# A change to a kernel

A Trainium2 kernel in raw Bass. Each change is traced through the code before it is run; then its result is given, and at the end why.

## The inputs

From the reference program:

~~~python
D_MODEL = 1024
BATCH = 1
SEQ = 256
DEPTH = 2
GRID_W = 64
CTX_LEN = 256
N_MIXERS = 2
N_HEADS = 16
N_KV_HEADS = 4
HEAD_DIM = D_MODEL // N_HEADS
GROUP = N_HEADS // N_KV_HEADS
Q_DIM = N_HEADS * HEAD_DIM
KV_DIM = N_KV_HEADS * HEAD_DIM
WINDOW = 128
BLOCK = 128
ROPE_THETA = 10000.0
ROPE_QUARTER = HEAD_DIM // 4
CONV_WIDTH = 3
D_FF = 2816
N_MOD = 9
RMS_EPS = 1e-6
NEG_INF = -1e30
HALF_STEP = 0.5
GROUP_WIDTH = 256
MIX_WIDTH = 4 * GROUP_WIDTH
Q_BLOCK = 128
EPS = 1e-6
A_HEADS = 4
A_HEAD_DIM = 64
IDX_HEADS = 8
IDX_DIM = 32
TOPK_MAX = 256
REL_BUCKETS = 32
REL_MAX_DIST = 128
B_HEADS = 4
B_KEY_DIM = 32
B_VAL_DIM = 64
B_GATE_RANK = 16
B_GATE_TAU = 16.0
B_CHUNK = 64
C_CHANNELS = 256
C_KERNEL = 31
D_HEADS = 4
D_Q_RANK = 256
D_KV_RANK = 128
D_NOPE = 64
D_ROPE = 32
D_V = 64
D_QK = D_NOPE + D_ROPE
IN_WIDTH = sum(IN_WIDTHS)
_drawn_inputs = setup_inputs
def setup_inputs(seed=0):
    out = dict(first_inputs(seed))
    for name, value in second_inputs(seed + 1).items():
        if name != "x":
            out[name + "_2"] = value
    return out
def setup_inputs(seed=0):
    import zlib
    import numpy as np
    out = dict(_drawn_inputs(seed))
    spreads = {}
    factors = {'attn_sink': 8.0,
     'a_q_norm_2': 8.0,
     'a_k_norm_2': 8.0,
     'b_gate_bias_2': 3.088,
     'b_out_norm_2': 3.081,
     'd_qa_norm_2': 8.0,
     'd_kva_norm_2': 4.753,
     'd_q_norm_2': 8.0,
     'd_k_norm_2': 8.0,
     'rel_bias_2': 2.851}
    for name, (base, spread) in spreads.items():
        noise = np.random.default_rng([zlib.crc32(name.encode()), seed]).standard_normal(out[name].shape)
        drawn = base * np.exp(spread * noise) if base else spread * noise
        out[name] = __import__('jax').numpy.asarray(drawn.astype(out[name].dtype))
    for name, factor in factors.items():
        out[name] = (out[name] * factor).astype(out[name].dtype)
    return out
~~~

## The kernel

This version passes the check below. Parts that the changes do not touch are left out, as marked.

~~~python
from contextlib import ExitStack
import numpy as np
import concourse.bass as bass
from concourse import mybir
F32 = mybir.dt.float32
F32R = mybir.dt.float32r
U32 = mybir.dt.uint32
ACT = mybir.ActivationFunctionType
ALU = mybir.AluOpType
AXX = mybir.AxisListType.X
P = 128
D = 1024
DC = D // P
T = 256
TT = T // P
DFF = 2816
FC = DFF // P
RING = 4
EPS = 1e-6
NMOD = 9
# ... lines 21 to 25 left out
SM, I_Q, C_A, C_G, D_Q, D_KV = 0, 1, 3, 5, 7, 9
# ... lines 27 to 40 left out
LEAD = 4
MODS = 36
STEPS = dict(gu=[(k,) for k in range(1, 16)],
             cin=[(1,), (3,), (4,), (5,), (6, 7), (8,), (10,), (11,)],
# ... lines 45 to 52 left out
def make_first():
    stages, weights, mod_pos, mod_unit = [], [], {}, {}
    at = dict(dense=0, pos=0, ffn=0, hid=0, conv=0, chain=1, post=0, wide=0)
# ... lines 56 to 58 left out
    def stage(kind, v, units, chain=None):
# ... lines 60 to 72 left out
        for m, (s, p) in enumerate(MOD_AT):
            if s == n:
                mod_pos[at["pos"] + p] = m + 4
                mod_unit[m + 4] = at["dense"] + (3 if kind == "cin" else 2) * (p + 1)
        weights.extend(units)
        at["dense"] += len(units)
        at["pos"] += POSITIONS[kind]
        if kind == "gu":
            at["ffn"] += 1
            at["hid"] += FC
        elif kind == "cin":
            at["hid"] += DC
            at["conv"] += 1
        stages.append(c)
    def ffn(v, name, chain):
        b = source[name]
        stage("gu", v, range(b, b + 2 * FC), chain)
        stage("dn", v, range(b + 2 * FC, b + 3 * FC))
    def conv(v, chain):
        b = source["conv"]
        stage("cin", v, range(b, b + 3 * DC), chain)
# ... lines 94 to 100 left out
    ffn(0, "ffn10", (1, (0, 2), (1, 0)))
    ffn(1, "ffn10", (0, (1, 0), (1, 1)))
    b = source["attn"]
    stage("qkv", 0, range(b, b + 12), (1, (1, 0), (1, 1)))
# ... lines 105 to 110 stand in the diff
             hid=REACHED["hid"], h=0, early_n=0)
    def add(kind, **k):
        plan.append((kind, dict(c) | k))
    def pre2(coef, update, early=True):
        add("pre2", coef=coef, update=update, early=early)
# ... lines 116 to 119 left out
    def gu(N, shift=False):
        add("gu", N=N, shift=shift)
        c["unit"] += 2 * FC
        c["ffn"] += 1
        c["fin"] += 1
        c["hid"] += FC
    def out(N, nk):
        add("out", N=N, nk=nk)
        c["unit"] += nk
        c["out"] += 1
    def post(N, coef, shift=False):
        add("post", N=N, coef=coef, shift=shift)
# ... lines 132 to 134 left out
    add("attn")
# ... lines 136 to 139 left out
    gu(T, shift=True)
    out(T, FC)
    post(T, (1, 2))
    for l in range(2):
        for part in range(3):
            if (l, part) == (0, 0):
                pre2((2, 0), None)
            if part != 1:
                gu(T)
                out(T, FC)
            else:
                add("mix", l=l)
# ... lines 152 to 154 left out
            weight = 1.0 if part == 1 else 0.5
            if (l, part) == (1, 2):
                add("add", weight=weight)
                c["x"] += DC
            else:
                c["x"] += DC
                pre2((2 + l + (part == 2), (part + 1) % 3), weight, part != 0)
# ... lines 162 to 164 left out
VEC = {}
def vec_columns():
    at = 0
    for name, n in [("g1", 12 * DC), ("g2", 6 * DC), ("convw", 3 * DC), ("bmod", 2 * NMOD * DC), ("sink", 16)] + [
            (f"{name}{l}", n) for l in range(2) for name, n in
            [("aq", 1), ("ak", 1), ("bg", 1), ("bo", 1), ("cw", 62), ("cb", 2), ("cn", 2), ("dqa", 2), ("dkva", 1),
             ("dq", 2), ("dk", 2)]]:
        VEC[name] = at
# ... lines 173 to 179 stand in the diff
            return ctx.enter_context(nc.sbuf_tensor(name, shape, dt))
        sems = {}
        def S(name):
            if name not in sems:
                sems[name] = es.enter_context(nc.semaphore(name))
            return sems[name]
# ... lines 186 to 191 left out
        w_hi = sb("w_hi", [P, RING, D], F32R)
        gt = sb("gt", [P, 2, 2 * T])
        ut = sb("ut", [P, 2, 2 * T])
        sq = sb("sq", [P, 2, 2 * T])
# ... lines 196 to 199 left out
        vec = sb("vec", [P, vecs.shape[1]])
        cv = sb("cv", [P, DC, 2])
        MOD = sb("MOD", [P, 2, NMOD * DC, 2])
        CA = sb("CA", [P, 2, 3, DC, 2])
        CG = sb("CG", [P, 2, 3, DC, 2])
        epsc = sb("epsc", [P, 1])
        zc = sb("zc", [P, 1])
        spare = sb("spare", [P, 1])
# ... lines 208 to 213 left out
        raw = sb("raw", [P, RING, D])
        w_lo = sb("w_lo", [P, RING, D], F32R)
# ... lines 216 to 221 left out
        hc = sq[:, :, T:2 * T]
# ... lines 223 to 227 left out
        with ExitStack() as c1:
            u_hi = sb("u_hi", [P, FC, T], F32R, c1)
            u_lo = sb("u_lo", [P, FC, T], F32R, c1)
            cu = sb("cu", [P, 2, T + 2], F32, c1)
            cy = sb("cy", [P, 2, T], F32, c1)
# ... lines 233 to 239 stand in the diff
            sb("norm_pad", [P, DC, 2 * T], F32, c1)
            gy = sb("gy", [P, DC, 2 * T], F32, c1)
            sb("sums_pad", [P, 3 * DC, T], F32, c1)
            sqe = sb("sqe", [P, DC, T], F32, c1)
        with ExitStack() as c1:
            sb("bias_pad", [P, 2 * FC * T + 2 * (T + 2) + 2 * T + DC * T], F32, c1)
# ... lines 246 to 249 left out
        with ExitStack() as c1:
# ... lines 251 to 254 left out
            atab = sb("atab", [P, attabs.shape[1]], F32, c1)
# ... lines 256 to 266 left out
        with ExitStack() as c1:
            Z = sb("Z", [P, N_IN + 2, T], F32, c1)
# ... lines 269 to 277 left out
            with ExitStack() as c2:
# ... lines 279 to 283 left out
                AT = sb("AT", [P, 4, T], F32, c2)
                kdT = sb("kdT", [P, TT, P], F32, c2)
                VB = sb("VB", [P, TT, 2 * P], F32, c2)
                ST = Z[:, C_A:C_A + 3, :]
            with ExitStack() as c2:
# ... lines 289 to 292 left out
                LG = sb("LG", [P, 2, 4, T], F32, c2)
# ... lines 294 to 337 left out
        def mod_tile(m, q):
            return headraw[:, 4 * m + q, :] if m < 3 else modraw[:, q, :]
# ... lines 340 to 345 left out
        def mod_block(pe, m):
            if m == 4:
                pe.wait_ge(S("init"), 2)
            elif m >= 5:
                pe.wait_ge(S("coef_ready"), m)
            pe.wait_ge(S(f"mod_landed{m % 4}"), 64 * (m // 4 + 1))
# ... lines 352 to 355 left out
            mm.then_inc(S("mod_summed"), 1)
        def mod_evacuate(act, m):
            act.wait_ge(S("mod_summed"), m + 1)
# ... lines 359 to 361 left out
        def mod_turn(pe, m):
            pe.wait_ge(S("mod_evac"), m + 1)
            if 2 <= m < 4:
                pe.wait_ge(S("coef_ready"), m - 1)
# ... lines 366 to 371 stand in the diff
            dve.wait_ge(S("mod_turned"), m + 1)
            halves_of = mod_turned(m).rearrange("p (c a h r) -> p a c h r", c=2, a=2, h=2)[:, :, :, :, 0:2]
            target = MOD[:, :, :, :].rearrange("p l n v -> p (l n) v")[:, 4 * m:4 * m + 4, :].rearrange(
                "p (h c) v -> p c h v", c=2)
            b = VEC["bmod"] + 4 * m
            bias = vec[:, b:b + 4].rearrange("p (h c) -> p c h", c=2).unsqueeze(3).broadcast_to([P, 2, 2, 2])
            dve.tensor_tensor(target, halves_of[:, 0], bias, ALU.add).then_inc(S("mod_added"), 1)
            dve.wait_ge(S("mod_added"), 2 * m + 1)
            ins = dve.tensor_tensor(target, target, halves_of[:, 1], ALU.add)
            ins.then_inc(S("mod_added"), 1)
            dve.wait_ge(S("mod_added"), 2 * m + 2)
            g = VEC["g1"] + (l * 6 + 2 * part) * DC
            at = j * DC
            for v in range(2):
                if m % 2 == 1 and j % 3 == 1:
                    ins = dve.scalar_tensor_tensor(CA[:, l, part, :, v], MOD[:, l, at:at + DC, v], 1.0,
                                                   vec[:, g:g + DC], ALU.add, ALU.mult)
                elif m % 2 == 1 and j % 3 == 2:
                    ins = dve.scalar_tensor_tensor(CG[:, l, part, :, v], MOD[:, l, at:at + DC, v],
                                                   1.0 if part == 1 else 0.5, vec[:, g + DC:g + 2 * DC],
                                                   ALU.mult, ALU.mult)
                elif v == 1:
                    ins = dve.memset(spare[:, 0:1], 0.0)
            ins.then_inc(S("coef_ready"), 1)
        def y_at(d):
            return ps[:, 2 + d // 2, T * (d % 2):T * (d % 2 + 1)]
        def in_first(pe, d, psum, v, h=None, done="unit_done"):
            s = d % RING
            r = slice(T * v, T * (v + 1))
# ... lines 401 to 407 left out
            mm.then_inc(S(done), 1)
# ... lines 409 to 421 left out
        def coef(c, t, v):
            l, part = c
            if l < 2:
                return CA[:, l, part, t, v:v + 1], MOD[:, l, 3 * part * DC + t, v:v + 1]
            at = VEC["g2"] + ((l - 2) * 3 + part) * DC + t
            return vec[:, at:at + 1], zc[:, 0:1]
# ... lines 428 to 430 left out
        def _(sp):
            def load(d):
                if d >= RING:
                    sp.wait_ge(S("lo_ready"), d - (RING - 1))
                sp.dma_start(raw[:, d % RING, :], wst[WEIGHTS[d]]).then_inc(S(f"raw_landed{d % RING}"), 16)
            def load_mod(m, q):
# ... lines 437 to 442 stand in the diff
                if m == 2:
                    load(0)
# ... lines 445 to 454 stand in the diff
            shift = WEIGHTS[start] - start
            with sp.Fori(start // 4, UNITS // 4) as i:
                for s in range(RING):
                    sp.wait_ge(S("lo_ready"), 4 * i + (s - 3))
                    sp.dma_start(raw[:, s, :], wst[4 * i + (s + shift)]).then_inc(S(f"raw_landed{s}"), 16)
            for d in range(UNITS // 4 * 4, UNITS):
                load(d)
            sp.wait_ge(S("x_ready"), NX)
            sp.dma_start(out, xT[:, :, 0:T]).then_inc(S("stored"), 16)
            sp.wait_ge(S("stored"), 16)
        @block.tensor
        def _(pe):
            def chain_pe(ch, step):
# ... lines 468 to 478 left out
                elif step == 10:
# ... lines 480 to 485 left out
                    else:
                        for t in range(DC):
                            pe.wait_ge(S("pre_sq"), 2 * q + t // 4 + 1)
                            mm = pe.matmul(ps[:, 6, 0:T], ones, sqc[:, t, :], start=(t == 0), stop=(t == DC - 1))
# ... lines 490 to 498 stand in the diff
                        chain_pe(c["chain"], step)
            def bias_row(h):
                if h == 0:
                    pe.wait_ge(S("rbb_ready"), 1)
# ... lines 503 to 505 left out
            def head_pe():
                pe.wait_ge(S("cv_ready"), 2)
                mod_block(pe, 0)
                pe.wait_ge(S("c_loaded"), 32)
# ... lines 510 to 516 left out
            def first_gu_pe(c):
                d, v, hid = c["dense"], c["v"], c["hid"]
                for k in range(FC):
# ... lines 520 to 524 left out
            def first_out_pe(c):
                d, nk, hid = c["dense"], c["nk"], c["hid"]
# ... lines 527 to 537 left out
            def first_conv_pe(c):
                d, v, hid, done = c["dense"], c["v"], c["hid"], DC * c["conv"]
                for n in range(DC):
                    if n >= 1:
                        pe.wait_ge(S("cu_ready"), done + n)
# ... lines 543 to 699 left out
            def mix_pe(c):
# ... lines 701 to 738 left out
                def level(v):
# ... lines 740 to 746 left out
                    for h in range(4):
                        r = slice(32 * h, 32 * h + 32)
                        for t in range(TT):
                            at = slice(P * t, P * (t + 1))
# ... lines 751 to 971 left out
        def _(act):
# ... lines 973 to 978 left out
            def square(c, N, n, src):
                if DC * c["norm"] + n - 1 > 0:
                    act.wait_ge(S("ss_done"), DC * c["norm"] + n - 1)
                act.activation(sq[:, n % 2, 0:N], src, ACT.Square).then_inc(S("sq_ready"), 1)
# ... lines 983 to 998 left out
            def chain_act(ch, step):
# ... lines 1000 to 1008 left out
                elif step == 4 and post:
                    act.wait_ge(S("post_ss"), r + 1)
                    act.wait_ge(S("pre_rstd"), q)
                    act.activation(rt[:, 0:T], ps[:, 6, 0:T], ACT.Sqrt, bias=epsc[:, 0:1],
                                   scale=1.0 / D).then_inc(S("post_rt"), 1)
# ... lines 1014 to 1023 left out
                elif step == 11:
# ... lines 1025 to 1029 left out
                    act.activation(rt[:, 0:T], ps[:, 6, 0:T], ACT.Sqrt, bias=epsc[:, 0:1],
                                   scale=1.0 / D).then_inc(S("pre_rt"), 1)
                elif step in (13, 14):
                    n = step - 13
                    act.wait_ge(S("chain_hf"), DC + 2 * (q - 1) + n + 1)
                    act.activation(h_hi[:, 4 * n:4 * n + 4, o], tnc[:, 4 * n:4 * n + 4, :],
# ... lines 1036 to 1042 stand in the diff
                        chain_act(c["chain"], step)
            def bias_copy(h):
                act.wait_ge(S("bias_rows"), h + 1)
                act.activation(sqb[:, 2 * (h % 2) + h // 2, :], ps[:, 7, 0:384], ACT.Copy,
                               scale=8.0).then_inc(S("bias_copied"), 1)
# ... lines 1048 to 1062 left out
                    act.activation(h_hi[:, t, 0:T], tnc[:, t, :], ACT.Identity).then_inc(S("chain_hi"), 1)
                bias_copy(3)
                hi_upto(act, 4)
            def first_gu_act(c):
# ... lines 1067 to 1072 stand in the diff
                    position_act(c, k)
# ... lines 1074 to 1079 stand in the diff
            def first_conv_act(c):
                d, hid, done = c["dense"], c["hid"], DC * c["conv"]
                chain_act(c["chain"], 0)
                for n in range(DC):
                    act.wait_ge(S("unit_done"), d + 3 * n + 2)
                    act.activation(gt[:, n % 2, 0:T], ps[:, 0, 0:T], ACT.Copy).then_inc(S("cg_ready"), 1)
                    hi_upto(act, d + 3 * n + 2 + LEAD)
                    act.wait_ge(S("cu_ready"), done + n + 1)
                    if n >= 2:
                        act.wait_ge(S("gated"), hid + n - 1)
                    w = VEC["convw"] + DC + n
                    act.activation(cy[:, n % 2, :], cu[:, n % 2, 1:T + 1], ACT.Copy,
                                   scale=vec[:, w:w + 1]).then_inc(S("cy_ready"), 1)
                    hi_upto(act, d + 3 * n + 3 + LEAD)
                    position_act(c, n)
            def first_qkv_act(c):
                d = c["dense"]
                act.wait_ge(S("unit_done"), d)
                act.dma_start(atab[:, :], attabs).then_inc(S("atab_loaded"), 16)
# ... lines 1099 to 1130 left out
            def gate(c, i, j):
                act.wait_ge(S("gate_scaled"), FC * c["fin"] + 2 * i + (j + 1))
# ... lines 1133 to 1144 left out
            def post_act(c):
                N = c["N"]
                l, part = c["coef"]
                load_root()
                if c["shift"]:
                    act.wait_ge(S("coef_ready"), MODS)
                    at = 3 * (part + 1) * DC
# ... lines 1152 to 1157 left out
            def attn_act(c):
# ... lines 1159 to 1162 left out
                def exponentials(p, hf):
# ... lines 1164 to 1167 left out
                    at = 2 * (p % 2) + hf
                    act.activation(pw[:, n, :], sw[:, n, :], ACT.Exp, scale=-1.0, bias=top_w[:, p // 2, at:at + 1],
                                   accum_out=sum_w[:, p // 2, at:at + 1]).then_inc(S("w_e"), 1)
# ... lines 1171 to 1194 left out
            def mix_act(c):
# ... lines 1196 to 1198 left out
                made = [2]
                def taps(n):
                    for q in range(made[0], made[0] + n):
                        need("c_tap", 2 * KTAPS, max(q - 3, 2))
                        act.activation(tap(q), hp[:, q % 2, q // 2:q // 2 + T], ACT.Copy,
                                       scale=vec[:, VEC[f"cw{l}"] + q:VEC[f"cw{l}"] + q + 1]).then_inc(S("c_prod"), 1)
# ... lines 1205 to 1214 left out
                act.dma_start(mtab[:, :], mixtabs).then_inc(S("mtab_loaded"), 16)
                for u in range(N_UNITS):
# ... lines 1217 to 1266 left out
                    elif u == 22:
                        need("m_evac", N_IN, B_R + 2)
                        act.activation(Z[:, B_R:B_R + 2, :], Z[:, B_R:B_R + 2, :], ACT.Silu).then_inc(S("b_silu"), 1)
# ... lines 1270 to 1292 left out
                for n in range(2):
                    ins = act.activation(DPq[:, n, :], DP[:, 0, :], ACT.Copy, scale=half_rows(n))
                ins.then_inc(S("d_half"), 1)
# ... lines 1296 to 1298 left out
                def exponentials(k):
                    kc = P * (k % TT + 1)
                    need("s_nm", 4, k + 1)
                    for h in range(4):
                        p = LG[:, k % 2, pair_slot(h), 0:kc]
                        ins = act.activation(p, p, ACT.Exp, scale=-1.0, bias=top_m[:, k, h:h + 1],
                                             accum_out=sum_m[:, k, h:h + 1])
                    ins.then_inc(S("s_e"), 1)
                def turned(k):
# ... lines 1308 to 1310 left out
                    for t in range(k % TT + 1):
                        ins = act.activation(PTm[:, k % 2, t, :], ps[:, 4 + t, :], ACT.Copy)
                    ins.then_inc(S("s_pt"), 1)
# ... lines 1314 to 1327 left out
                act.activation(hc[:, :, :], hc[:, :, :], ACT.Silu).then_inc(S("c_silu"), 1)
                turned(3)
            act.dma_start(cv[:, :, :], cvec).then_inc(S("c_loaded"), 16)
            act.dma_start(tabs[:, 0:2 * P], ctabs[:, 0:2 * P]).then_inc(S("c_loaded"), 16)
            act.dma_start(xT[:, :, 0:T], xin[:, :, 0:T]).then_inc(S("x_loaded"), 16)
            act.dma_start(vec[:, :], vecs).then_inc(S("vec_loaded"), 16)
            act.dma_start(rl, relb).then_inc(S("mtab_loaded"), 16)
            act.dma_start(oh, onehot).then_inc(S("mtab_loaded"), 16)
            act.dma_start(xT[:, :, T:2 * T], xin[:, :, T:2 * T]).then_inc(S("z_loaded"), 16)
            act.dma_start(tabs[:, 2 * P:], ctabs[:, 2 * P:]).then_inc(S("small_loaded"), 16)
            act.dma_start(bupt[64:80, :, :], bup).then_inc(S("small_loaded"), 16)
            act.wait_ge(S("c_loaded"), 32)
            act.wait_ge(S("init"), 1)
            act.activation(cv[:, :, :], cv[:, :, :], ACT.Silu).then_inc(S("cv_ready"), 1)
# ... lines 1342 to 1368 left out
        def _(dve):
# ... lines 1370 to 1378 left out
            def pre2_dve(c):
                for t in range(DC + 2 if c["update"] is not None else 0):
                    if t < DC:
                        wait_y(dve, c, t)
                        dve.scalar_tensor_tensor(xT[:, t, 0:T], ps[:, out_bank(t), 0:T], c["update"], xT[:, t, 0:T],
                                                 ALU.mult, ALU.add).then_inc(S("x_ready"), 1)
# ... lines 1385 to 1409 left out
            def up_part(c, i, j, bank):
# ... lines 1411 to 1414 left out
                dve.tensor_tensor(sq[:, j, 0:T], ps[:, bank, 0:T], rstd[:, 0:T], ALU.mult).then_inc(S("up_scaled"), 1)
                dve.wait_ge(S("up_scaled"), FC * c["fin"] + 2 * i + (j + 1))
                dve.wait_ge(S("silu_done"), FC * c["ffn"] + 2 * i + (j + 1))
                dve.wait_ge(S("ulo_ready"), hid + 2 * i + (j + 1))
                if c["shift"]:
                    dve.wait_ge(S("up_shift"), 2 * i + (j + 1))
                    dve.scalar_tensor_tensor(ut[:, j, 0:T], sq[:, j, 0:T], shifts[:, j, 1:2], gt[:, j, 0:T],
                                             ALU.add, ALU.mult).then_inc(S("gated"), 1)
                else:
                    dve.tensor_tensor(ut[:, j, 0:T], gt[:, j, 0:T], sq[:, j, 0:T], ALU.mult).then_inc(S("gated"), 1)
            def tree(made, n):
                for k, w in enumerate((4, 2, 1)):
                    if k:
                        dve.wait_ge(S(made), n + k)
                    dve.tensor_tensor(sqc[:, 0:w, :], sqc[:, 0:w, :], sqc[:, w:2 * w, :], ALU.add).then_inc(S(made), 1)
            def chain_dve(ch, step):
# ... lines 1431 to 1441 left out
                elif step in (5, 6) and ch["post"] is not None:
                    n = step - 5
                    l, part = ch["post"]
                    dve.wait_ge(S("coef_ready"), 18 * l + 6 * part + 6)
# ... lines 1446 to 1451 left out
                    dve.tensor_tensor(xT[:, k, o], xT[:, k, o], gyc[:, k, :], ALU.add).then_inc(S("xadd_dve"), 1)
# ... lines 1453 to 1455 left out
                elif step in (12, 13):
                    n = step - 12
                    l, part = ch["pre"]
                    k = slice(4 * n, 4 * n + 4)
# ... lines 1460 to 1463 left out
                    dve.tensor_tensor(tnc[:, k, :], xT[:, k, o], rstd[:, 0:T].unsqueeze(1).broadcast_to([P, 4, T]),
# ... lines 1465 to 1467 left out
                    dve.wait_ge(S("coef_ready"), 18 * l + 6 * part + 4)
                    dve.wait_ge(S("chain_tn"), 2 * q + n + 1)
                    for t in range(4 * n, 4 * n + 4):
                        m = 3 * part * DC + t
                        ins = dve.tensor_scalar(tnc[:, t, :], tnc[:, t, :], CA[:, l, part, t, v:v + 1], MOD[:, l, m, v:v + 1],
                                                ALU.mult, ALU.add)
                    ins.then_inc(S("chain_hf"), 1)
                elif step in (14, 15):
                    n = step - 14
                    k = slice(4 * n, 4 * n + 4)
                    dve.wait_ge(S("chain_hi"), DC + 2 * (q - 1) + n + 1)
                    dve.tensor_tensor(h_lo[:, k, o], tnc[:, k, :], h_hi[:, k, o],
# ... lines 1480 to 1486 stand in the diff
                        chain_dve(c["chain"], step)
            def head_dve():
                chain = dict(q=0, r=0, o=0, post=None, pre=(0, 0))
                dve.wait_ge(S("mtab_loaded"), 32)
                dve.tensor_copy(rbb[:, :, :], rl.unsqueeze(2).broadcast_to([32, 4, P])).then_inc(S("rbb_ready"), 1)
# ... lines 1492 to 1500 left out
                dve.wait_ge(S("coef_ready"), 4)
                dve.wait_ge(S("chain_tn"), 2)
                for t in range(DC + 2):
                    if t < DC:
                        dve.tensor_scalar(tnc[:, t, :], tnc[:, t, :], CA[:, 0, 0, t, 0:1], MOD[:, 0, t, 0:1],
                                          ALU.mult, ALU.add).then_inc(S("chain_hf"), 1)
# ... lines 1507 to 1513 left out
            def first_gu_dve(c):
                d, hid, done = c["dense"], c["hid"], FC * c["ffn"]
                for k in range(FC):
                    dve.wait_ge(S("silu_done"), done + k + 1)
                    dve.wait_ge(S("ulo_ready"), hid + k + 1)
                    dve.tensor_tensor(ut[:, k % 2, 0:T], gt[:, k % 2, 0:T], ps[:, k % 2, T:2 * T],
# ... lines 1520 to 1531 stand in the diff
                    dve.memset(cu[:, :, 0:1], 0.0)
                    dve.memset(cu[:, :, T + 1:T + 2], 0.0).then_inc(S("cy_tap"), 1)
                    dve.wait_ge(S("cy_tap"), 1)
                for n in range(DC):
                    dve.wait_ge(S("cg_ready"), done + n + 1)
                    dve.tensor_tensor(cu[:, n % 2, 1:T + 1], gt[:, n % 2, 0:T], ps[:, 0, T:2 * T],
                                      ALU.mult).then_inc(S("cu_ready"), 1)
                    lo_upto(dve, d + 3 * n + 2 + LEAD)
                    dve.wait_ge(S("cy_ready"), done + n + 1)
                    dve.wait_ge(S("cu_ready"), done + n + 1)
                    for m, o in ((0, 0), (2, 2)):
                        w = VEC["convw"] + DC * m + n
                        dve.scalar_tensor_tensor(cy[:, n % 2, :], cu[:, n % 2, o:o + T], vec[:, w:w + 1],
                                                 cy[:, n % 2, :], ALU.mult, ALU.add).then_inc(S("cy_tap"), 1)
                        dve.wait_ge(S("cy_tap"), 2 * (done + n) + (2 if o == 0 else 3))
                    dve.wait_ge(S("unit_done"), d + 3 * n + 3)
                    dve.wait_ge(S("ulo_ready"), hid + n + 1)
# ... lines 1549 to 1554 stand in the diff
                    if n < 8:
                        lo_upto(dve, d + n + 1 + LEAD)
                    if n % 2 and n // 2 < POSITIONS["qkv"]:
                        position_dve(c, n // 2)
                    for step in QKV_DVE.get(n, ()):
# ... lines 1560 to 1568 left out
            def post_dve(c, follower):
                N = c["N"]
                l, part = c["coef"]
                if c["shift"]:
                    dve.wait_ge(S("shift_ready"), 1)
                    at = 3 * (part + 1) * DC
                    dve.tensor_tensor(h_lo[:, :, T:T + 2], MOD[:, l, at:at + DC, 0:1].broadcast_to([P, DC, 2]),
                                      h_hi[:, :, T:T + 2], ALU.subtract).then_inc(S("shift_ready"), 1)
                for t in range(DC):
                    dve.wait_ge(S("sq_ready"), DC * c["norm"] + t + 1)
                    dve.tensor_scalar(gy[:, t, 0:N], ps[:, out_bank(t), 0:N], CG[:, l, part, t, 0:1], None,
                                      ALU.mult).then_inc(S("gy_ready"), 1)
                recip(c, N)
                for t in range(DC + 3):
# ... lines 1583 to 1585 left out
                    if 1 <= t <= DC:
                        dve.wait_ge(S("yn_ready"), DC * c["post"] + t)
                        dve.tensor_tensor(xT[:, t - 1, 0:N], xT[:, t - 1, 0:N], gy[:, t - 1, 0:N],
                                          ALU.add).then_inc(S("x_ready"), 1)
                    if t >= 3:
                        low_part(follower, t - 3)
            def add_dve(c):
                for t in range(DC):
                    wait_y(dve, c, t)
                    dve.scalar_tensor_tensor(xT[:, t, 0:T], ps[:, out_bank(t), 0:T], c["weight"], xT[:, t, 0:T],
                                             ALU.mult, ALU.add).then_inc(S("x_ready"), 1)
            def attn_dve(c):
# ... lines 1598 to 1600 left out
                for n in range(5):
# ... lines 1602 to 1608 left out
                    dve.tensor_tensor(dst, rp1[:, n % 2], rp2[:, n % 2], ALU.add).then_inc(S("w_rope"), 1)
# ... lines 1610 to 1634 left out
                def divide(cc):
                    dve.wait_ge(S("w_e"), 5 * cc + 5)
                    dve.tensor_tensor(sum_w[:, cc, :], sum_w[:, cc, :], sink_w[:, cc, :], ALU.add).then_inc(S("w_own"), 1)
# ... lines 1638 to 1657 left out
            def mix_dve(c):
                b, d, l, hid = c["unit"], c["unit"], c["l"], c["hid"]
                V = lambda name, i=0: vec[:, VEC[f"{name}{l}"] + i:VEC[f"{name}{l}"] + i + 1]
# ... lines 1661 to 1663 left out
                def then(ins):
                    ins.then_inc(S("dve_step"), 1)
# ... lines 1666 to 1668 left out
                def index_add(m):
# ... lines 1670 to 1673 left out
                    for n in range(2):
# ... lines 1675 to 1678 left out
                        else:
                            dve.scalar_tensor_tensor(acc, RI(m)[:, n, 0:kc], wcol, acc, ALU.mult,
                                                     ALU.add).then_inc(S("i_a"), 1)
# ... lines 1682 to 1698 left out
                def keep_level(v):
                    need("b_lv", LEVELS + 1, v + 1)
                    need("b_at", LEVELS + 1, v) if v else need("b_zero", 1, 1)
                    if v == LEVELS:
                        mask = levm[:, v:v + 1, :].bitcast(U32).broadcast_to([P, 4, T])
                        ins = dve.copy_predicated(AT[:, :, :], mask, ps[:, 4:8, 0:T])
                    else:
# ... lines 1706 to 1708 left out
                        ins = dve.copy_predicated(later(AT[:, :, :]), mask,
                                                  ps[:, 4:8, 0:P].rearrange("p h (n s) -> p h n s", s=s))
                    ins.then_inc(S("b_at"), 1)
                for u in range(N_UNITS):
# ... lines 1713 to 1730 left out
                    if u == 1:
                        need("b_gate", 1, 1)
                        dve.tensor_scalar(G1, ps[:, 7, 0:T], V("bg"), None, ALU.add).then_inc(S("b_g"), 1)
                        need("b_g", 1, 1)
                    elif u == 3:
# ... lines 1736 to 1739 left out
                        dve.tensor_tensor_scan(bb, scanm, G1, 0.0, ALU.mult, ALU.add).then_inc(S("b_sum"), 1)
# ... lines 1741 to 1748 left out
                    elif u == 14:
                        need("m_ss1", 2, 2)
                        for m in range(3):
                            r = ps[:, 3, T:2 * T] if m == 2 else ps[:, 3, 0:T]
                            g = V("dkva") if m == 2 else V("dqa", m)
                            ins = dve.scalar_tensor_tensor(cnf[:, m, :], Z[:, D_Q + m, :], g, r, ALU.mult, ALU.mult)
                        ins.then_inc(S("d_cf"), 1)
# ... lines 1756 to 1763 left out
                    elif u == 21:
                        need("b_st", 1, 1)
                        for k in range(3):
                            ins = dve.tensor_tensor(ST[:, k, :], ps[:, 5 + k, 0:T], bmask, ALU.mult)
                        then(ins)
                        for k in (1, 2):
                            e = EB[:, LEVELS, 64 * k + 63:64 * k + 64]
                            dve.scalar_tensor_tensor(ST[:, k, :], ST[:, k - 1, :], e, ST[:, k, :], ALU.mult,
                                                     ALU.add).then_inc(S("b_s"), 1)
# ... lines 1773 to 1795 left out
                dve.tensor_tensor(OB[:, :, 64:T], OB[:, :, 64:T], ps[:, 5, :].rearrange("p (a t) -> p a t", a=2)[:, :, 64:T],
                                  ALU.add).then_inc(S("b_oi"), 1)
# ... lines 1798 to 1805 left out
                dve.tensor_tensor(DP, r1, r2, ALU.add).then_inc(S("d_r"), 1)
# ... lines 1807 to 1812 left out
                def top(k):
# ... lines 1814 to 1818 left out
                    for h in range(4):
                        g = pair_slot(h)
                        added = caus0[:, k0:k0 + kc] if k < TT else BI(qb)[:, 0:kc]
                        ins = dve.tensor_tensor_reduce(LG[:, k % 2, g, 0:kc],
# ... lines 1823 to 1825 left out
                    ins.then_inc(S("s_nm"), 1)
                def scale(k):
# ... lines 1828 to 1832 left out
                    dve.tensor_tensor(onm[:, k % 2, :].rearrange("p (h v) -> p h v", h=4),
                                      ps[:, 6 + k % 2, 0:T].rearrange("p (h v) -> p h v", h=4),
                                      sum_m[:, k, :].unsqueeze(2).broadcast_to([P, 4, 64]), ALU.mult).then_inc(S("s_on"), 1)
                def values_out(k):
# ... lines 1837 to 1840 left out
                    ins = dve.tensor_copy(ut[:, 0:2, P * qb:P * (qb + 1)],
                                          ps[:, 6 + k % 2, T:2 * T].rearrange("p (c q) -> p c q", c=2))
                    ins.then_inc(S("s_uc"), 1)
                    if qb == 1:
                        need("s_uc", 4, k + 1)
                        dve.memset(spare[:, 0:1], 0.0).then_inc(S("gated"), 2)
# ... lines 1847 to 1871 left out
                for ch in range(2):
                    ins = dve.scalar_tensor_tensor(hc[:, ch, :], hc[:, ch, :], V("cn", ch), rm[:, 3 * T:4 * T],
                                                   ALU.mult, ALU.mult)
                ins.then_inc(S("c_n"), 1)
# ... lines 1876 to 1887 left out
            dve.memset(ps[:, 7, 0:T], 0.0).then_inc(S("cv_ready"), 1)
# ... lines 1889 to 1914 left out
        def _(pool):
            pool.memset(stepper[:, 0:1], 0.0).then_inc(S("ulo_ready"), 1)
            pool.memset(stepper[:, 1:2], 0.0).then_inc(S("ulo_ready"), 1)
            def pre2_pool(c):
                if not c["early"]:
                    return
                for t in range(2, DC):
# ... lines 1922 to 1924 left out
                    pool.tensor_tensor(sqe[:, t % 2, :], sqe[:, t % 2, :], sqe[:, t, :], ALU.add).then_inc(S("sq_added"), 1)
            def depthwise(c):
                l = c["l"]
                cw, cb = VEC[f"cw{l}"], VEC[f"cb{l}"]
                def tap_add(n):
                    pool.wait_ge(S("c_prod"), 2 * (KTAPS - 1) * l + n - 1)
                    pool.wait_ge(S("c_tap"), 2 * KTAPS * l + n - 1)
                    pool.tensor_tensor(hc[:, n % 2, :], hc[:, n % 2, :], tap(n), ALU.add).then_inc(S("c_tap"), 1)
# ... lines 1933 to 1940 left out
                pool.tensor_tensor(EB[:, LEVELS + 1, :].rearrange("p (n s) -> p n s", s=64), w,
                                   w[:, :, 63:64].broadcast_to([P, 4, 64]), ALU.subtract).then_inc(S("b_e"), 1)
                pool.memset(AT[:, :, :], 0.0).then_inc(S("b_zero"), 1)
                pool.wait_ge(S("hp_ready"), l + 1)
                for ch in range(2):
                    pool.tensor_scalar(hc[:, ch, :], hp[:, ch, 0:T], vec[:, cw + ch:cw + ch + 1], vec[:, cb + ch:cb + ch + 1],
                                       ALU.mult, ALU.add).then_inc(S("c_tap"), 1)
# ... lines 1948 to 1967 left out
            def chain_pool(ch, step):
                q, r, o = ch["q"], ch["r"], slice(T * ch["o"], T * (ch["o"] + 1))
                if step in (5, 6) and ch["post"] is not None:
# ... lines 1971 to 1973 left out
                    pool.tensor_tensor(xT[:, k, o], xT[:, k, o], gyc[:, k, :], ALU.add).then_inc(S("xadd_pool"), 1)
# ... lines 1975 to 1986 left out
            for kind, c in PLAN:
# ... lines 1988 to 1993 left out
                elif kind == "attn":
                    for k in range(DC + 2):
                        if k < DC:
# ... lines 1997 to 1999 left out
                            pool.tensor_copy(rsb[:, k % 2, :].rearrange("p (b v) -> p b v", b=4),
                                             sum_w[:, k, :].unsqueeze(2).broadcast_to([P, 4, 64])).then_inc(S("w_rsb"), 1)
# ... lines 2002 to 2017 left out
def weight_stream(a):
    units = []
    HD = 64
    def ffn(gu, down):
        g, u = in_units(gu[:, :DFF]), in_units(gu[:, DFF:])
        units.extend([np.stack([g, u], 1).reshape(2 * FC, P, D), out_units(down)])
    def ffn3(gate, up, down):
        units.extend([np.stack([in_units(gate), in_units(up)], 1).reshape(2 * FC, P, D), out_units(down)])
    for l in range(2):
        if l == 0:
            ffn(a["ffn_w_gu"][0, 0], a["ffn_w_down"][0, 0])
            w = in_units(a["conv_w_in"][0]).reshape(3, DC, P, D).transpose(1, 0, 2, 3)
            units.append(w[:, [1, 2, 0]].reshape(3 * DC, P, D))
            units.append(out_units(a["conv_w_out"][0]))
            ffn(a["ffn_w_gu"][0, 1], a["ffn_w_down"][0, 1])
        else:
            ffn(a["ffn_w_gu"][l, 0], a["ffn_w_down"][l, 0])
            w = a["attn_w_qkv"][0]
            order = [head_of(c, h) for c in range(8) for h in range(2)]
            q = w[:, :1024].reshape(D, 16, HD)[:, order].reshape(D, 1024)
            wo = a["attn_w_o"][0].reshape(16, HD, D)[order].reshape(1024, D)
            units.extend([in_units(q), in_units(w[:, 1024:]), out_units(wo)])
            ffn(a["ffn_w_gu"][l, 1], a["ffn_w_down"][l, 1])
    for l in range(2):
        ffn3(a["ffn1_gate_2"][l], a["ffn1_up_2"][l], a["ffn1_down_2"][l])
        w = a["w_in_2"][l]
        z = np.zeros((D, P), w.dtype)
        small = z.copy()
        small[:, 0:32], small[:, 32:64] = w[:, 1024:1056], w[:, 2744:2776]
        small[:, 64:80], small[:, 96:104] = w[:, 1576:1592], w[:, 1056:1064]
        parts = [small, w[:, 768:1024], w[:, 1848:2360], w[:, 2360:2744], w[:, 1064:1576], w[:, 0:512], w[:, 1592:1848],
                 w[:, 512:768]]
        ins = in_units(np.concatenate(parts, 1))
        q = a["d_uq_2"][l].reshape(2, P, 4, 96)
        uq = np.zeros((2, P, 4 * P), w.dtype)
        uq[..., 0:2 * P] = q[..., :64].reshape(2, P, 2 * P)
        uq[..., 2 * P:3 * P] = q[:, :, [0, 2, 1, 3], 64:].reshape(2, P, P)
        kv = a["d_ukv_2"][l].reshape(P, 4, P)
        ukv = np.zeros((P, D), w.dtype)
        ukv[:, 0:2 * P], ukv[:, 2 * P:4 * P] = kv[..., :64].reshape(P, 2 * P), kv[..., 64:].reshape(P, 2 * P)
        units.extend([ins[:UQ], uq.transpose(1, 0, 2).reshape(1, P, D), ukv[None], ins[UQ:]])
        units.append(out_units(a["w_out_2"][l].reshape(4, 256, D)[ORDER].reshape(1024, D)))
        ffn3(a["ffn2_gate_2"][l], a["ffn2_up_2"][l], a["ffn2_down_2"][l])
# ... lines 2061 to 2067 stand in the diff
        v[:, VEC[name]:VEC[name] + m.shape[1]] = m
    put("g1", cols(a["norm_g"]))
    put("g2", cols(np.stack([a["ffn1_norm_2"], a["mix_norm_2"], a["ffn2_norm_2"]], 1)))
    put("convw", cols(a["conv_w"][0]))
    put("bmod", cols(a["b_mod"]))
    put("sink", np.broadcast_to(a["attn_sink"][0][[head_of(c, h) for c in range(8) for h in range(2)]], (P, 16)))
    for l in range(2):
# ... lines 2075 to 2079 left out
        put(f"cb{l}", cols(a["c_dw_b_2"][l]))
# ... lines 2081 to 2083 left out
        for n in "qk":
            g = a[f"d_{n}_norm_2"][l]
            v[:, VEC[f"d{n}{l}"]], v[:, VEC[f"d{n}{l}"] + 1] = np.tile(g[:64], 2), np.tile(g[64:], 4)
# ... lines 2087 to 2095 left out
def tables():
# ... lines 2097 to 2103 left out
    ctabs = np.concatenate([one, np.eye(P, dtype=f), rotation(0, 4, 16), caus, ((caus - 1) * f(3e38)).astype(f), bmask, spread], 1)
# ... lines 2105 to 2112 left out
    att = np.concatenate([band.reshape(P, -1), C, Sn, C * f(0.125), Sn * f(0.125)], 1)
# ... lines 2114 to 2117 left out
    for s in (32, 16, 8, 4, 2, 1):
        lev.append((j // (2 * s) == i // (2 * s)) & (j // s % 2 == 0) & (i // s % 2 == 1))
    lev.append(j == i)
    lev = np.stack(lev, 1).astype(f).reshape(P, -1)
    scan = np.broadcast_to((k % 64 != 0).astype(f), (P, T))
# ... lines 2123 to 2133 left out
    onehot = (np.arange(32)[:, None] == buck[None]).astype(f)
    return [np.ascontiguousarray(m.astype(f)) for m in (ctabs, att, mix, onehot)]
def chunked(x):
    return x.T.reshape(DC, P, -1).transpose(1, 0, 2)
def host(a):
    a = {k: np.asarray(v) for k, v in a.items()}
# ... lines 2140 to 2146 stand in the diff
def kernel(**inputs):
    from concourse import bacc
    from concourse.bass_utils import run_bass_kernel_spmd
    arrays = host(inputs)
# ... lines 2151 to 2153 left out
    build(nc, *args, out)
    r = run_bass_kernel_spmd(nc, [arrays], core_ids=[0]).results[0]["out"]
    return np.ascontiguousarray(r.transpose(1, 0, 2).reshape(D, T).T)[None]
~~~

## The check

Each version is built for the chip and then run in the instruction-level simulator with its race detector on. The run must end, and the outputs must be finite and agree with the reference within bounds. A version can fail by a data race, a semaphore race, a deadlock, NaN or inf, wrong values, a read of memory that it has not written, or a refusal by the build. The simulator fills memory that was never written with NaN and refuses most reads of bytes that still belong to an earlier tile.

## Change 1, to the kernel above

~~~diff
--- before.py
+++ after.py
@@ -105,6 +105,52 @@
     stages[-1]["hz"] = newest[1]
     return stages, weights, mod_pos, mod_unit, at, b + 12
 FIRST, WEIGHTS, MOD_POS, MOD_UNIT, REACHED, NEXT_WEIGHT = make_first()
+FIRST_DOT = 22
+SLOTS = 3
+DOTS_GU = ((0,) * 22,
+           (0, 1, 1, 0, 0, 0, 1, 0, 1, 1, 0, 0, 0, 1, 1) + (1,) * 7)
+DOTS_CIN = (0,) * 8
+CB_AT = (9, 6)
+DOTS_FROM = (9, 8)
+def make_dots():
+    wanted = [(n, v) for n in range(4 * FIRST_DOT, 4 * MODS) for v in range(2 if n < 4 * 28 else 1)]
+    at, free_after, made_at, place = {}, {}, {}, 0
+    done = 0
+    def fill(key, count, made):
+        nonlocal done
+        here = wanted[done:done + count]
+        if here:
+            at[key] = here
+            for n, v in here:
+                made_at[n] = made
+        done += len(here)
+    for c in FIRST:
+        n, d = c["n"], c["dense"]
+        if c["kind"] == "gu":
+            for k in range(FC):
+                if (n, 2 * k) >= DOTS_FROM:
+                    fill((n, k), DOTS_GU[0 if n == 0 else 1][k], d + 2 * k + 2 + LEAD)
+        elif c["kind"] == "dn":
+            for k in range(FC):
+                if (n, k) >= DOTS_FROM:
+                    fill((n, k), 1, d + k + 1 + LEAD)
+        elif c["kind"] == "cin":
+            for k in range(DC):
+                if (n, k) >= DOTS_FROM:
+                    fill((n, k), DOTS_CIN[k], d + 3 * k + 3 + LEAD)
+    assert done == len(wanted)
+    order = sorted(made_at)
+    loads = {}
+    for i, n in enumerate(order):
+        if i >= SLOTS:
+            loads.setdefault(made_at[order[i - SLOTS]] + 4, []).append(n)
+            assert made_at[order[i - SLOTS]] + 1 < made_at[n]
+    ends, count = {}, 0
+    for n in order:
+        count += 2 if n < 4 * 28 else 1
+        ends[n] = count
+    return at, loads, ends
+DOTS, DOT_LOADS, DOT_END = make_dots()
 def make_plan():
     plan = []
     c = dict(unit=REACHED["dense"], norm=0, pre2=0, x=0, out=0, post=0, ffn=REACHED["ffn"], fin=0,
@@ -173,7 +219,7 @@
         at += n
     return at
 NVEC = vec_columns()
-def build(nc, xin, wst, wmod, cvec, vecs, ctabs, attabs, mixtabs, bup, relb, onehot, out):
+def build(nc, xin, wst, wmod, wrow, crow, cvec, vecs, ctabs, attabs, mixtabs, bup, relb, onehot, out):
     es = ExitStack()
     with es:
         def sb(name, shape, dt=F32, ctx=es):
@@ -233,7 +279,7 @@
             sqc = sb("sqc", [P, DC, T], F32, c1)
             gyc = sb("gyc", [P, DC, T], F32, c1)
             tnc = sb("tnc", [P, DC, T], F32, c1)
-            modraw = sb("modraw", [P, 4, D], F32, c1)
+            modraw = sb("modraw", [P, SLOTS + 2, D], F32, c1)
         with ExitStack() as c1:
             headraw = sb("headraw", [P, 12, D], F32, c1)
         with ExitStack() as c1:
@@ -366,6 +412,42 @@
             for n in range(2):
                 mm = pe.transpose(mod_turned(m)[:, P * n:P * (n + 1)], modb[:, m % 2, P * n:P * (n + 1)], ident)
             mm.then_inc(S("mod_turned"), 1)
+        cb = modraw[:, SLOTS:SLOTS + 2, :]
+        product = sq[:, :, :].rearrange("p a t -> p (a t)")
+        def dot_slot(n):
+            return (n - 4 * FIRST_DOT) % SLOTS
+        def landed_before(n):
+            return 64 * ((FIRST_DOT - dot_slot(n) + 3) // 4)
+        def mod_dots(dve, key):
+            for n, v in DOTS.get(key, ()):
+                i = n - 4 * FIRST_DOT
+                l, at = n // (NMOD * DC), n % (NMOD * DC)
+                j, part = at // DC, at // DC // 3
+                if v == 0:
+                    if i == 0:
+                        dve.wait_ge(S("cv_ready"), 3)
+                    dve.wait_ge(S(f"mod_landed{dot_slot(n)}"), landed_before(n) + 16 * (i // SLOTS + 1))
+                b = VEC["bmod"] + n
+                vs = 2 if n < 4 * 28 else 1
+                if DOT_END[n] - vs + v:
+                    dve.wait_ge(S("mod_dot"), DOT_END[n] - vs + v)
+                dve.tensor_tensor_reduce(product, modraw[:, dot_slot(n), :], cb[:, v, :], 1.0, vec[:, b:b + 1], ALU.mult,
+                                         ALU.add, MOD[:, l, at, v:v + 1]).then_inc(S("mod_dot"), 1)
+                if at % DC == DC - 1 and v == vs - 1:
+                    dve.wait_ge(S("mod_dot"), DOT_END[n])
+                    g = VEC["g1"] + (l * 6 + 2 * part) * DC
+                    r = slice(j * DC, j * DC + DC)
+                    for w in range(vs):
+                        if j % 3 == 1:
+                            ins = dve.scalar_tensor_tensor(CA[:, l, part, :, w], MOD[:, l, r, w], 1.0, vec[:, g:g + DC],
+                                                           ALU.add, ALU.mult)
+                        elif j % 3 == 2:
+                            ins = dve.scalar_tensor_tensor(CG[:, l, part, :, w], MOD[:, l, r, w],
+                                                           1.0 if part == 1 else 0.5, vec[:, g + DC:g + 2 * DC],
+                                                           ALU.mult, ALU.mult)
+                        elif w == vs - 1:
+                            ins = dve.memset(spare[:, 0:1], 0.0)
+                    ins.then_inc(S("coef_ready"), 2)
         def mod_finish(dve, m):
             l, j = m // 18, m % 18 // 2
             part = j // 3
@@ -437,6 +519,13 @@
                 if m >= 4:
                     sp.wait_ge(S("mod_summed"), m)
                 sp.dma_start(mod_tile(m, q), wmod[m, q]).then_inc(S(f"mod_landed{m % 4}"), 16)
+            def load_dot(n):
+                i = n - 4 * FIRST_DOT
+                if i == 0:
+                    sp.wait_ge(S("mod_summed"), FIRST_DOT)
+                elif i >= SLOTS:
+                    sp.wait_ge(S("mod_dot"), DOT_END[n - SLOTS])
+                sp.dma_start(modraw[:, dot_slot(n), :], wrow[i]).then_inc(S(f"mod_landed{dot_slot(n)}"), 16)
             for m in range(4):
                 for q in range(4):
                     load_mod(m, q)
@@ -445,10 +534,17 @@
                     load(1)
             for d in range(2, REACHED["dense"]):
                 load(d)
-                for m in range(4, MODS):
+                for m in range(4, FIRST_DOT):
                     first = max(MOD_UNIT[m - 1] + 8, 0) if m > 4 else 3
                     if first <= d < first + 4:
                         load_mod(m, d - first)
+                if d == (3 if FIRST_DOT == 4 else MOD_UNIT[FIRST_DOT - 1] + 8):
+                    load_dot(4 * FIRST_DOT)
+                    sp.dma_start(cb, crow).then_inc(S("c_loaded"), 16)
+                    for i in range(1, SLOTS):
+                        load_dot(4 * FIRST_DOT + i)
+                for n in DOT_LOADS.get(d, ()):
+                    load_dot(n)
             for d in range(REACHED["dense"], (REACHED["dense"] + 3) // 4 * 4):
                 load(d)
             start = (REACHED["dense"] + 3) // 4 * 4
@@ -490,9 +586,9 @@
                         mm.then_inc(S("pre_ss"), 1)
             def position_pe(c, k):
                 p = c["pos"] + k
-                if p in MOD_POS:
+                if p in MOD_POS and MOD_POS[p] < FIRST_DOT:
                     mod_block(pe, MOD_POS[p])
-                if p - 2 in MOD_POS:
+                if p - 2 in MOD_POS and MOD_POS[p - 2] < FIRST_DOT:
                     mod_turn(pe, MOD_POS[p - 2])
                 if c["chain"] is not None and c["kind"] != "qkv" and k < len(STEPS[c["kind"]]):
                     for step in STEPS[c["kind"]][k]:
@@ -1036,7 +1132,7 @@
                                    ACT.Identity).then_inc(S("chain_hi"), 1)
             def position_act(c, k):
                 p = c["pos"] + k
-                if p - 1 in MOD_POS:
+                if p - 1 in MOD_POS and MOD_POS[p - 1] < FIRST_DOT:
                     mod_evacuate(act, MOD_POS[p - 1])
                 if c["chain"] is not None and c["kind"] != "qkv" and k < len(STEPS[c["kind"]]):
                     for step in STEPS[c["kind"]][k]:
@@ -1067,6 +1163,9 @@
                 d = c["dense"]
                 chain_act(c["chain"], 0)
                 for k in range(FC):
+                    if (c["n"], k) == CB_AT:
+                        act.wait_ge(S("c_loaded"), 48)
+                        act.activation(cb, cb, ACT.Silu).then_inc(S("cv_ready"), 1)
                     act.wait_ge(S("unit_done"), d + 2 * k + 2)
                     act.activation(gt[:, k % 2, 0:T], ps[:, k % 2, 0:T], ACT.Silu).then_inc(S("silu_done"), 1)
                     hi_upto(act, d + 2 * k + 2 + LEAD)
@@ -1074,6 +1173,9 @@
             def first_out_act(c):
                 d = c["dense"]
                 for k in range(c["nk"]):
+                    if (c["n"], k) == CB_AT:
+                        act.wait_ge(S("c_loaded"), 48)
+                        act.activation(cb, cb, ACT.Silu).then_inc(S("cv_ready"), 1)
                     hi_upto(act, d + k + 1 + LEAD)
                     if k % 2:
                         position_act(c, k // 2)
@@ -1480,7 +1582,7 @@
                                       ALU.subtract).then_inc(S("chain_h_ready"), 1)
             def position_dve(c, k):
                 p = c["pos"] + k
-                if p - 3 in MOD_POS:
+                if p - 3 in MOD_POS and MOD_POS[p - 3] < FIRST_DOT:
                     mod_finish(dve, MOD_POS[p - 3])
                 if c["chain"] is not None and c["kind"] != "qkv" and k < len(STEPS[c["kind"]]):
                     for step in STEPS[c["kind"]][k]:
@@ -1520,12 +1622,15 @@
                                       ALU.mult).then_inc(S("gated"), 1)
                     lo_upto(dve, d + 2 * k + 2 + LEAD)
                     position_dve(c, k)
+                    mod_dots(dve, (c["n"], k))
             def first_out_dve(c):
                 d = c["dense"]
                 for k in range(c["nk"]):
                     lo_upto(dve, d + k + 1 + LEAD)
                     if k % 2:
                         position_dve(c, k // 2)
+                    if c["kind"] == "dn":
+                        mod_dots(dve, (c["n"], k))
             def first_conv_dve(c):
                 d, hid, done = c["dense"], c["hid"], DC * c["conv"]
                 if c["conv"] == 0:
@@ -1549,6 +1654,7 @@
                     dve.tensor_tensor(ut[:, n % 2, 0:T], cy[:, n % 2, :], ps[:, 1, 0:T], ALU.mult).then_inc(S("gated"), 1)
                     lo_upto(dve, d + 3 * n + 3 + LEAD)
                     position_dve(c, n)
+                    mod_dots(dve, (c["n"], n))
             def first_qkv_dve(c):
                 d = c["dense"]
                 for n in range(12):
@@ -2061,7 +2167,9 @@
     return np.concatenate(units, 0)
 ORDER = [1, 3, 2, 0]
 def mod_stream(a):
-    return np.ascontiguousarray(a["w_mod"].reshape(2, 4, 2, P, 18, 512).transpose(0, 4, 1, 3, 2, 5).reshape(MODS, 4, P, D))
+    return np.ascontiguousarray(a["w_mod"].reshape(2, 4, 2, P, 18, 512).transpose(0, 4, 1, 3, 2, 5).reshape(MODS, 4, P, D)[:FIRST_DOT])
+def mod_rows(a):
+    return np.ascontiguousarray(a["w_mod"].transpose(0, 2, 1).reshape(4 * MODS, P, D)[4 * FIRST_DOT:])
 def vectors(a):
     v = np.zeros((P, NVEC), np.float32)
     def put(name, m):
@@ -2140,7 +2248,8 @@
     ctabs, att, mix, onehot = tables()
     return dict(
         xin=np.ascontiguousarray(np.concatenate([chunked(a["x"][0]), chunked(a["ctx"][0])], 2)),
-        wst=weight_stream(a), wmod=mod_stream(a),
+        wst=weight_stream(a), wmod=mod_stream(a), wrow=mod_rows(a),
+        crow=np.ascontiguousarray(np.broadcast_to(np.stack([a["c"][0], a["c_ctx"]]), (P, 2, D))),
         cvec=np.ascontiguousarray(np.stack([cols(a["c"]), cols(a["c_ctx"])], 2)),
         vecs=vectors(a), ctabs=ctabs, attabs=att, mixtabs=mix,
         bup=np.ascontiguousarray(a["b_gate_up_2"].transpose(1, 0, 2)), relb=a["rel_bias_2"], onehot=onehot)
~~~

### Trace

1. The hunks in order.
- `make_dots` builds a host-side schedule of dot products for modulation columns n = 88..143, with `SLOTS = 3`.
- `build` takes `wrow` and `crow`.
- `modraw` grows from 4 to 5 rows of D.
- `mod_dots` on Vector writes `sq` (as `product`), `MOD`, `CA`, `CG` and `spare`. It uses `mod_landed0..2`, `mod_dot` and `coef_ready`.
- SP gains `load_dot`, the `crow` load on `c_loaded`, and the `DOT_LOADS` lookups. Its `load_mod` loop stops at m = 21.
- `position_pe`, `position_act` and `position_dve` skip m >= 22.
- ACT applies Silu to `cb` at `CB_AT` and increments `cv_ready`.
- The host slices `wmod` and adds `wrow` and `crow`.

2. Does the schedule consume all dots? Columns 88..111 need two (48) and 112..143 need one (32), 80 in all. The order visible in the stages (ffn, ffn, conv, conv, ffn, ffn, then `ffn10` twice, two stages each) makes 9 a "dn", 10 "gu", 11 "dn", 12 "gu", 13 "dn". Stage 9 from k = 8 gives 14. `DOTS_GU[1]` sums to 7 + 7 = 14. The running total is 14, 28, 50, 64, then 16 more in stage 13, reaching 80 at k = 15. The assertion holds, and all dots precede the qkv stage. The early stage lines are left out, so the numbering is inferred.

3. Is the `coef_ready` total kept? m = 0..21 give 22. Column 88 is l = 1, at = 16, j = 2, a group start. Groups j = 2..8 are seven, each adding 2: 22 + 14 = 36 = MODS. The wait for CG of (1,0) is 18 + 6 = 24, met after j = 2. The wait for (1,1) CA is 28, met after j = 4. The 28th comes at dot 48, inside stage 11, ahead of stage 14 whose chain asks for (1,1). `post_act` waits for 36. All values match their producers.

4. Are v = 1 coefficients missing where read? j = 2, 3, 4 get both. From j = 5 only v = 0 is written. Printed late readers use `CG[:, l, part, t, 0:1]` and `MOD[:, l, at:at + DC, 0:1]`; chain readers for v = 1 end at post (1,0) and pre (1,1), which are j = 2, 3, 4. Nothing printed reads an unwritten v = 1 entry.

5. Semaphores `mod_landed`. `landed_before`: slot 0 gives 64 * (25 // 4) = 384, and m = 0,4,..,20 are six blocks, 384. Slot 1: 24 // 4 = 6, m = 1..21, six blocks. Slot 2: 23 // 4 = 5, m = 2..18, five. The first dots wait for 400, 400 and 336. Could old increments meet a new wait? `load_dot(88)` waits `mod_summed` 22, by which all block loads landed and were summed. Could two DMAs share one semaphore in flight? A reload of a slot waits `mod_dot >= DOT_END[n - 3]`, and that dot waited for its own load. The Trainium skill's warning on DMA semaphores (two in flight sharing one) is therefore not triggered.

6. Slot memory. Column 88 sits in slot 0, 89 in 1, 90 in 2, 91 in 0 again, after `DOT_END[88] = 2`. Column 143 is i = 55, slot 1, after column 140. The block matmuls reading `modraw` are complete at `mod_summed` 22. `cb` is rows 3..4, loaded after that same wait on the same SP program, so the old q = 3 reader is finished.

7. The extra row. In its scope the sizes are 22528 + 22528 + 2064 + 2048 + three of 8192 = 73744, and 5 * 4096 more make 94224, formerly 90128. `headraw` covers 49152 bytes and `sqe` ends at 65536, so neither reaches row 4. `bias_pad` is 57360 bytes, as much as the sizes ahead of `gyc` sum to; the tensors behind it are left out. The attention and Z scopes are partly left out, so the total cannot be formed. Is `atab` loaded over live rows? That load waits unit_done at the qkv start, and the last dot is in stage 13, three stages back; later `lo_ready` work on Vector carries that order through TensorE.

8. `c_loaded` and `cv_ready`. The waits for 32 and for 2 occur in the head. The third `c_loaded` DMA comes after `mod_summed` 22, and TensorE passed those head waits first. `cb` is activated after 48, and the third `cv_ready` increment follows. Vector waits 3 before its first dot, covering every later dot by program order.

9. Can SP's new wait block? The load for n stands at `made_at[n-3] + 4`. `load(d)` there needs `lo_ready` = made_at + 1. In "dn" with single dots, n is three positions after n - 3, so Vector reaches that count before asking for n. In two-dot columns the v = 0 dot is five positions after n - 3's v = 1 dot. For gu to dn, k = 19 gives d' + 0 and dn k = 0 gives d' + 5. For dn to gu, the last is d'' + 4 and the next d'' + 6. SP's wait for n - 3 needs only units already loaded. No cycle appears.

10. The first load stands at `MOD_UNIT[21] + 8`, the place where `load_mod(22, 0)` waited for the same `mod_summed` 22. Is it early enough for ACT at (9, 6)? ACT has lifted to d9 + 10 there, so `MOD_UNIT[21]` must be at most d9 + 5. `MOD_AT` is left out; nothing printed contradicts it.

11. `product` is `sq`, 2 * 512 = 1024 columns, equal to D. Successive dots write it, and each waits for `mod_dot` of all earlier ones: column 88 v = 1 waits 1, column 89 v = 0 waits 2. In the first part ACT's chain squares use `sqc`. The printed users of `sq` (`square`, `up_part`, `hc`) come later, after Vector has passed stage 13. Aliases in the left-out lines are not known.

12. Operands: Vector reads two SBUF tensors of [P, 1024], both from partition 0, plus a [P,1] bias, and writes a [P,1] accumulator. Starts share a quadrant, so the Trainium skill's hang condition for VectorE does not arise. Coefficients are formed after `mod_dot >= DOT_END[n]`, which closes the same-engine read of a fresh accumulator that the skill warns about.

13. Data: `w_mod` transposed to (2, 9216, 1024) and reshaped gives row n = l * 72 + column chunk, matching `MOD[:, l, at]` and `bmod + n`. `crow` stacks c first, then context, matching v. The scale 1.0 and bias start give the full sum. The `host` key order equals the `build` parameter order.

14. The riskiest new access is the reload of a `modraw` slot under a dot, closed by `sp.wait_ge(S("mod_dot"), DOT_END[n - SLOTS])`. Residual risk lies in the left-out `MOD_AT`, aliases of `sq` and the space total. The counts agree everywhere they can be traced, so the forecast is a pass.

Verdict before the run: it passes the check (chance of passing: 75 in 100).

### Result

The version passed the check. It also gave the right result on a Trainium2 chip.

## Why change 1 passed

A near version failed with a data race:

~~~text
RaceCondition: Single-core race (core 0)
WRITE(sq) without proper synchronization with prior op WRITE(sq) which is DVE instruction #620, but this WRITE is only synchronized with DVE instructions through #616.
Prior Instruction I-24961 : DVE TENSOR_TENSOR_REDUCE wait:S[mod_landed0]>=400 out=[dt.float32@sq_set:[[1024, 128], [1, 1024]], dt.float32@MOD_set+176:[[288, 128], [1, 1]]] in=[dt.float32@modraw_set:[[5120, 128], [1, 1024]], dt.float32@modraw_set+3072:[[5120, 128], [1, 1024]], dt.float32@vec_set+256:[[482, 128], [1, 1]], 1] isa_opcode=174 verify=True op_name=TENSOR_TENSOR_REDUCE rd1_en=True subdim=0 shape=CustomDveShape.TTSS imm2=0.0 row=1 perf_max=0 stateful=False 
[cut]
~~~

From that version to this one:

~~~diff
--- before.py
+++ after.py
@@ -429,7 +429,9 @@
                     dve.wait_ge(S(f"mod_landed{dot_slot(n)}"), landed_before(n) + 16 * (i // SLOTS + 1))
                 b = VEC["bmod"] + n
+                vs = 2 if n < 4 * 28 else 1
+                if DOT_END[n] - vs + v:
+                    dve.wait_ge(S("mod_dot"), DOT_END[n] - vs + v)
                 dve.tensor_tensor_reduce(product, modraw[:, dot_slot(n), :], cb[:, v, :], 1.0, vec[:, b:b + 1], ALU.mult,
                                          ALU.add, MOD[:, l, at, v:v + 1]).then_inc(S("mod_dot"), 1)
-                vs = 2 if n < 4 * 28 else 1
                 if at % DC == DC - 1 and v == vs - 1:
                     dve.wait_ge(S("mod_dot"), DOT_END[n])
~~~

All dots write the same scratch: `product` is the whole of `sq`, 2 × 512 = 1024 columns. The place most easily broken is therefore two successive dots on Vector.

`dve.wait_ge(S("mod_dot"), DOT_END[n] - vs + v)` keeps them apart. The first dot waits for no `mod_dot` count. Column 88 with v = 1 waits for 1, and column 89 with v = 0 waits for 2 (`DOT_END[89]` = 4). Each dot thus starts after every earlier dot has completed.

The near version lacks exactly this wait. Its message names as prior write a `TENSOR_TENSOR_REDUCE` that waits `mod_landed0` >= 400, writes `MOD` offset 176 = 2 × (72 + 16), and reads `vec` offset 256 = 168 + 88. That is column 88 with v = 0. The later write is cut off; it is likely column 88 with v = 1. It was synchronized only through DVE instruction #616, while the prior write is #620.

The rule comes from the message: queue order on Vector does not count as order between two writes of the same bytes. The skill page on VectorE describes a same-engine read-after-write hazard, not this write pair. `product` is scratch that no printed line reads. Harm on a chip from the near version was not run.

The slot reloads are closed by `sp.wait_ge(S("mod_dot"), DOT_END[n - SLOTS])`.

The trace in hindsight. Step 11 decided it: it found that `product` is shared and gave the waits 1 and 2 correctly. Step 14 ranked the slot reload as riskier than this pair.

Step 9 is false where it says of dn to gu "the next d''+6". `DOTS_GU[1]` begins with 0, so the first dot is at k = 1 and `made_at` is d''+8. No cycle follows from either value.

Step 2 calls the stage order "visible", yet part of it is left out; its totals 14, 28, 50, 64 and 80 recount correctly. Step 10 rested on the left-out `MOD_AT`, step 7 on an unformed space total, and step 11 on unseen uses of `sq`. The pass settles these for this version.

To carry over. When a change adds repeated Vector instructions that all write the same bytes of one scratch tensor, check that a wait on a completion count covering the previous write, or an explicit drain, stands before each, even if nothing reads the scratch.
